# A change to a kernel

A Trainium2 kernel in raw Bass. Each change is traced through the code before it is run; then its result is given, and at the end why.

## The inputs

From the reference program:

~~~python
D_MODEL = 1024
BATCH = 1
SEQ = 256
DEPTH = 2
HEAD_DIM = 64
HGRN_WIDTH = D_MODEL // 4
HGRN_HEADS = HGRN_WIDTH // HEAD_DIM
HGRN_KEY_DIM = HEAD_DIM
HGRN_VAL_DIM = HEAD_DIM
HGRN_KEY_WIDTH = HGRN_HEADS * HGRN_KEY_DIM
HGRN_CHUNK = 64
ATTN_WIDTH = 3 * D_MODEL // 8
ATTN_HEADS = ATTN_WIDTH // HEAD_DIM
DILATED_PAIRS = ((128, 1), (512, 4), (2048, 16))
ATTN_BLOCK = 128
NUM_BUCKETS = 32
MAX_DISTANCE = 2048
SSM_WIDTH = D_MODEL - HGRN_WIDTH - ATTN_WIDTH
SSM_HEADS = SSM_WIDTH // HEAD_DIM
SSM_GROUPS = 2
SSM_STATE = 128
SSM_CONV = 4
SSM_CHUNK = 64
SSM_CONV_CH = SSM_WIDTH + 2 * SSM_GROUPS * SSM_STATE
MIX_WIDTH = HGRN_WIDTH + ATTN_WIDTH + SSM_WIDTH
IN_SIZES = (HGRN_KEY_WIDTH, HGRN_KEY_WIDTH, HGRN_WIDTH, HGRN_WIDTH, ATTN_WIDTH, ATTN_WIDTH, ATTN_WIDTH, SSM_WIDTH, SSM_CONV_CH, SSM_HEADS)
IN_COLS = 2 * HGRN_KEY_WIDTH + 2 * HGRN_WIDTH + 3 * ATTN_WIDTH + SSM_WIDTH + SSM_CONV_CH + SSM_HEADS
PEER_HEADS = 8
PEER_NKEYS = 128
PEER_DKEY = 128
def setup_inputs(seed=0):
    out = dict(first_inputs(seed))
    for name, value in second_inputs(seed + 1).items():
        if name != "x":
            out[name + "_2"] = value
    return out
def setup_inputs(seed=0):
    import zlib
    import numpy as np
    out = dict(_drawn_inputs(seed))
    spreads = {}
    factors = {'hgrn_norm_w': 5.056,
     'q_norm_w': 8.0,
     'k_norm_w': 8.0,
     'rel_bias': 2.783,
     'ssm_d': 4.402,
     'ffn_norm_w': 8.0,
     'ret_gn_2': 8.0,
     'sg_ln_2': 8.0,
     'norm_xa_2': 8.0,
     'norm_mem_2': 8.0,
     'norm_ffn_2': 3.745,
     'final_norm_2': 2.852}
    for name, (base, spread) in spreads.items():
        noise = np.random.default_rng([zlib.crc32(name.encode()), seed]).standard_normal(out[name].shape)
        drawn = base * np.exp(spread * noise) if base else spread * noise
        out[name] = jnp.asarray(drawn.astype(out[name].dtype))
    for name, factor in factors.items():
        out[name] = (out[name] * factor).astype(out[name].dtype)
    return out
~~~

## The kernel

This version passes the check below. Parts that the changes do not touch are left out, as marked.

~~~python
from collections import defaultdict
from contextlib import ExitStack, contextmanager
import numpy as np
import concourse.bass as bass
from concourse import mybir
ALU = mybir.AluOpType
ACT = mybir.ActivationFunctionType
AX = mybir.AxisListType
F32 = mybir.dt.float32
F32R = mybir.dt.float32r
U32 = mybir.dt.uint32
F16 = mybir.dt.float16
I32 = mybir.dt.int32
P = 128
T = 256
D = 1024
TT = T // P
KD = D // P
DEPTH = 2
# ... lines 20 to 31 left out
NKEYS, TOPK, PEER_HEADS = 128, 16, 8
# ... lines 33 to 37 left out
BLOCKS = NKEYS // 2
GROUP = 8
GROUPS_OF_TOKENS = T // GROUP
GATE_BANKS = (0, 1, 2, 3)
GATE_SCALE = 2.0 ** 14
FEW = GROUP // 2
SUMS = T // FEW
STAGES = 4
GATES = T * NKEYS // 2
HELD = BLOCKS // 2
# ... lines 48 to 50 left out
LEAD = HELD // 2 - 2
GATE_SPLIT = [LEAD, LEAD + 1]
QUARTER = [5 + s for s in range(SUMS)]
LATE_BY = [sum(QUARTER[2 * n + 1] <= 4 * i + 4 for n in range(GROUPS_OF_TOKENS)) for i in range(HELD - LEAD)]
LATE_BY[-1] = GROUPS_OF_TOKENS
LEAD_SPLIT = [1, 2, 3, 5, 6, 8, 9, 10, 12, 13]
LEAD_LOADS = [2, 0, 1, 3, 5, 4, 6, 7, 8, 9, 10, 12, 11, 13, *GATE_SPLIT]
LEAD_PLACE = {0: (1, 0), 1: (0, 1), 2: (0, 0), 3: (1, 1)}
for _n, _b in enumerate(LEAD_LOADS[4:]):
    LEAD_PLACE[_b] = LEAD_PLACE[_n]
# ... lines 61 to 66 stand in the diff
HELD_SLOTS = 4
BACK = {15 + 2 * k: k for k in range(8)}
IN2 = 3 * 256 + 2 * 256 + 2 * 512 + 512 + 3 * D
RET_HEADS, RET_V = 4, 128
# ... lines 71 to 79 left out
FRONT = [(j, n) for j, block in enumerate(HYBRID_BLOCKS[:8]) for n in range(2 if block[4] == 256 else 4)] + MIX_ORDER
QUERY_ORDER = [(10, 0), (10, 1), (11, 0), (11, 1), (10, 2), (10, 3), (11, 2), (11, 3)]
FRONT += QUERY_ORDER
FRONT_SLOTS = 6
EARLY, LATE = range(4), range(4, CONV_TILES)
HI_SLOTS, RAW_SLOTS, CHUNK_SIZE = 4, 8, 1024
# ... lines 86 to 138 left out
COLUMNS = {"w_in": IN1, "w_out": D, "peer_w_query": D, "w_in_2": IN2, "w_a_out_2": D, "w_b_out_2": D, "w_c_out_2": D,
# ... lines 140 to 158 left out
    def __init__(self, before=None):
        self.known = before
        self.marks, self.per, self.turns, self.semaphores = {}, {}, {}, {}
class Program:
# ... lines 163 to 165 left out
    def count(self, name=None, stream=None):
        counted = stream or self.own_name
        self.counts[counted] += 1
        if name:
            name = self.named(name)
            assert name not in self.steps.marks, name
            self.steps.marks[name] = (counted, [(loop, base[counted]) for loop, _, base in self.path],
                                      self.counts[counted])
        return self.steps.semaphores[counted], 16 if stream else 1
# ... lines 175 to 221 left out
    def at(self, name, back=0):
        if self.steps.known is None:
            return self.steps.semaphores["dma_start"], 1
        marks = self.steps.known.marks
        if self.named(name) in marks:
            return self.value(*marks[self.named(name)], back)
        last = [f"{name}@hybrid{DEPTH - 1}"]
        return self.value(*marks[next(k for k in (name, *last) if k in marks)], back)
# ... lines 230 to 257 left out
        at = 2 * (T + P) + REL + n * P
# ... lines 259 to 262 left out
        at = h * (T + P)
# ... lines 264 to 266 left out
    at = 4 * (T + P)
# ... lines 268 to 273 left out
def build(nc, dram, out, steps):
    ctx = ExitStack()
    with ctx:
        def sb(name, shape, dt=F32):
            return ctx.enter_context(nc.sbuf_tensor(name, shape, dt))
# ... lines 279 to 282 left out
        with nc.sbuf_tensor("h_t", [P, KD, T], F32) as HT:
            pass
        HT_LO = sb("h_t_lo", [P, KD, T], F32R)
        with nc.sbuf_tensor("ring_lo", [P, RAW_SLOTS, CHUNK_SIZE], F32R) as RAW_LO:
            pass
# ... lines 288 to 295 stand in the diff
        HPAR = sb("hybrid_params", [P, N_HYBRID])
        LB = sb("lower", [P, 16])
        STAT = sb("stat", [P, 128])
# ... lines 299 to 305 stand in the diff
        with ExitStack() as second:
            second.enter_context(nc.sbuf_tensor("before_ya", [P, 3 * 512], F32))
            YA_HI = second.enter_context(nc.sbuf_tensor("ya_hi", [P, 2, T], F32R))
        GELU = sb("gelu", [P, 2, 512])
        COEF_HI, COEF_LO = sb("coef_hi", [P, 2, 512], F32R), sb("coef_lo", [P, 2, 512], F32R)
        KEYS = sb("keys", [P, P])
        with nc.sbuf_tensor("out_lo", [P, OUT_SLOTS, D], F32R) as OUT_LO:
            pass
        with nc.sbuf_tensor("hot_second1", [P, GROUP, 2, P], F16) as HOT2_ODD:
            pass
        sb("odd_room", [P, 2 * GROUP * P])
        with nc.sbuf_tensor("hk_first", [P, T, 2], F16) as HK_FIRST, nc.sbuf_tensor("hk_second", [P, T, 2], F16) as HK_SECOND, \
                nc.sbuf_tensor("gate_parts", [P, 2, T, 2], F16) as PARTS:
            pass
        sb("parts_room", [P, 4 * T])
        HOT2 = (HOT2_EVEN, HOT2_ODD)
        with nc.sbuf_tensor("arena", [P, 32768 + STAGES * GROUP * 64], F32) as ARENA:
            pass
        with ExitStack() as second:
            def over(name, shape, dt=F32R):
                return second.enter_context(nc.sbuf_tensor(name, shape, dt))
# ... lines 327 to 330 left out
            W_HI = over("w_hi", [P, HI_SLOTS, CHUNK_SIZE])
# ... lines 332 to 335 left out
        with nc.sbuf_tensor("held_lo", [P, HELD, 512], F32R) as HELD_LO:
            pass
        with nc.sbuf_tensor("before_gate_hi", [P, 17 * 512], F32), nc.sbuf_tensor("gate_hi0", [P, D], F32R) as GATE_HI0, \
                nc.sbuf_tensor("lead_x_hi", [P, KD, T], F32R) as LEAD_X_HI, nc.sbuf_tensor("lead_x_lo", [P, KD, T], F32R) as LEAD_X_LO, \
                nc.sbuf_tensor("first_hi", [P, 2, D], F32R) as FIRST_HI:
            pass
        DOWN_HI, DOWN_LO = sb("down_hi", [P, 2, 2 * D], F32R), sb("down_lo", [P, 2, 2 * D], F32R)
        UP_HI, UP_LO = sb("up_hi", [P, 2, 2 * D], F32R), sb("up_lo", [P, 2, 2 * D], F32R)
        with nc.sbuf_tensor("held_hi", [P, HELD_SLOTS, 512], F32R) as HELD_HI:
            pass
        with nc.sbuf_tensor("gate_hi1", [P, D], F32R) as GATE_HI1, nc.sbuf_tensor("gate_hi2", [P, D], F32R) as GATE_HI2:
# ... lines 347 to 408 left out
        packed, at = [], 0
# ... lines 410 to 465 left out
        def front_hi(j, n):
            slot = FRONT.index((j, n)) % FRONT_SLOTS
            k, w = front_shape(j)
            return (OUT_LO, OUT_HI)[slot // 3][:, slot % 3, 0:k * w].rearrange("p (k w) -> p k w", w=w)
        def split_block(sp, l, j, n):
# ... lines 471 to 474 left out
            k, cols, slot = front_shape(j)[0], COLUMNS[name], 4 * (j % 2) + n
            ap = bass.AP(tensor=dram[name].tensor, offset=l * (D * cols) + k * n * P * cols + c0,
                         ap=[[cols, P], [P * cols, k], [1, w]])
            sp.e.dma_start(front_raw(j, n, RAW), ap).then_inc(*sp.count(f"h{j}c{n}_in", f"dma_w{slot}"))
        def front_high(a, *chunks):
            for j, n in chunks:
# ... lines 481 to 484 left out
                a.e.activation(front_hi(j, n), front_raw(j, n, RAW), ACT.Copy).then_inc(*a.count(f"h{j}c{n}_hi"))
        def front_low(v, *chunks):
            for j, n in chunks:
                v.e.wait_ge(*v.at(f"h{j}c{n}_hi"))
                v.e.tensor_tensor(front_raw(j, n, RAW_LO), front_raw(j, n, RAW), front_hi(j, n).bitcast(F32), ALU.subtract) \
                    .then_inc(*v.count(f"h{j}c{n}_lo"))
        def front_chunk(pe, j, n, tag, x, free=()):
# ... lines 492 to 496 left out
            hi, lo = front_hi(j, n), front_raw(j, n, RAW_LO)
            last = KD // k - 1
            if j in (0, 4, 5, 10, 11):
                for c in range(-(-w // P)):
                    cw = min(P, w - c * P)
                    for kc in range(k):
                        for i, (y, z) in enumerate(((hi, x[0]), (hi, x[1]), (lo, x[0]))):
                            m = pe.e.matmul(PS[0:cw, 2 * (j % 2) + c // 2, (c % 2) * T:(c % 2 + 1) * T],
                                            y[:, kc, c * P:c * P + cw], z[:, k * n + kc, :],
                                            start=n == 0 and c % 2 == 0 and kc == 0 and i == 0,
                                            stop=n == last and kc == k - 1 and i == 2, skip_group_check=True)
            else:
                for t in range(TT):
                    o = slice(t * P, (t + 1) * P)
                    for kc in range(k):
                        for i, (z, y) in enumerate(((x[0], hi), (x[0], lo), (x[1], hi))):
                            m = pe.e.matmul(PS[:, 2 * (j % 2) + t, 0:w], z[:, k * n + kc, o], y[:, kc, :],
                                            start=n == 0 and kc == 0 and i == 0, stop=n == last and kc == k - 1 and i == 2)
# ... lines 515 to 521 stand in the diff
                return (GATE_HI0, GATE_HI1, GATE_HI2)[(2 * (b - LEAD) + j) % 3][:, :]
# ... lines 523 to 528 stand in the diff
                n = 2 * (b - LEAD) + j - 3
                return f"act_half{LEAD + n // 2}{n % 2}" if n >= 0 else "h11_mm"
            n = 2 * LEAD_SPLIT.index(b) + j - LEAD_SLOTS
            return f"act_half{LEAD_SPLIT[n // 2]}{n % 2}" if n >= 0 else "h11_mm"
        def lead_raw(b, j, of):
            slot, part = LEAD_PLACE[b]
            return of[:, 4 * slot + 2 * part + j, :]
        def lead_high(a, b, js=(0, 1)):
            a.e.wait_ge(*a.at(f"down_in{b}"))
            for j in js:
                a.e.wait_ge(*a.at(lead_slot_free(b, j)))
                a.e.activation(lead_slot(b, j), lead_raw(b, j, RAW), ACT.Copy).then_inc(*a.count(f"lead_hi{b}{j}"))
        def lead_low(e, b, j):
            e.e.wait_ge(*e.at(f"lead_hi{b}{j}"))
            e.e.tensor_tensor(lead_raw(b, j, RAW_LO), lead_raw(b, j, RAW), lead_slot(b, j).bitcast(F32), ALU.subtract) \
                .then_inc(*e.count(f"lead_lo{b}{j}"))
        def lead_lows(p, sort):
            p.e.wait_ge(*p.at(sort))
            for b, j in LOWS[sort]:
                lead_low(p, b, j)
        def place_taken(b):
            users = [i for i in LOADS[:LOADS.index(b)] if LEAD_PLACE[i] == LEAD_PLACE[b]]
            slot, part = LEAD_PLACE[b]
            return f"act_mm{users[-1]}" if users else f"h{10 + slot}c{2 * part + 1}_mm"
        def held_block(sp, b, l):
            slot, part = LEAD_PLACE[b]
            ap = bass.AP(tensor=dram["peer_down"].tensor, offset=l * (NKEYS * NKEYS * D) + b * (2 * P * D),
                         ap=[[D, P], [P * D, 2], [1, D]])
            view = RING[:, slot, 2 * D * part:2 * D * (part + 1)].rearrange("p (j n) -> p j n", j=2)
            sp.e.dma_start(view, ap).then_inc(*sp.count(f"down_in{b}", f"dma_{'up' if part else 'down'}{slot}"))
        def peer_block(sp, which, b, slot, l, name=None):
            n = 2 * D
            if which == "down":
                ap = bass.AP(tensor=dram["peer_down"].tensor, offset=l * (NKEYS * NKEYS * D) + b * (2 * P * D),
                             ap=[[D, P], [P * D, 2], [1, D]])
                view = RING[:, slot, 0:n].rearrange("p (j n) -> p j n", j=2)
            else:
                ap = bass.AP(tensor=dram["peer_up"].tensor, offset=l * (NKEYS * NKEYS * D) + b * (2 * D),
# ... lines 567 to 572 stand in the diff
            early, late = s * FEW * 64, late_stage(s // 2) + s % 2 * FEW * 64
            whole = ARENA[:, early:early + 1]
            return bass.AP(tensor=whole.tensor, offset=whole.offset,
                           ap=[whole.ap[0], [late - early, 2], [64, FEW], [1, 64]])
        def gate_sums(s):
            return PS[:, GATE_BANKS[s % len(GATE_BANKS)], :].rearrange("p (k h n) -> p h k n", k=FEW, h=2)
        def raw(which, slot):
            return RING[:, slot, 0:2 * D] if which == "down" else RING[:, slot, 2 * D:4 * D]
        def act_bank(b):
            return 4 + b % 2
        def act_of(b):
            return ARENA[:, GATES + 512 * b:GATES + 512 * (b + 1)]
        def out_slot(b, j):
            return (2 * b + j) % OUT_SLOTS
        def out_slot_free(b, j):
            n = 2 * b + j - OUT_SLOTS
            return f"out_mm{n // 2}{n % 2}"
        def held_slot(b):
            return HELD_HI[:, b % HELD_SLOTS, :]
        def up_raw(b, j):
            return RING[:, b % 2, (2 + j) * D:(3 + j) * D]
# ... lines 594 to 603 left out
        def enter_scaled(v, s, weight, t, half):
            v.e.wait_ge(*v.at(f"t{t}{half}@in{s}"))
            w = weight[:, 4 * half:4 * half + 4].unsqueeze(2).broadcast_to([P, 4, P])
            v.e.tensor_tensor(HT[:, 4 * half:4 * half + 4, t * P:(t + 1) * P],
                              PS[:, 4 + 2 * t + half, :].rearrange("p (k n) -> p k n", k=4), w, ALU.mult) \
                .then_inc(*v.count(f"m{t}{half}@in{s}"))
        def enter_high(a, s, half):
            for t in range(TT):
                o = (slice(None), slice(4 * half, 4 * half + 4), slice(t * P, (t + 1) * P))
                a.e.wait_ge(*a.at(f"m{t}{half}@in{s}"))
                a.e.activation(HT_HI[o], HT[o], ACT.Copy).then_inc(*a.count(f"h{t}{half}@in{s}"))
        def enter_low(v, s, t, half):
            o = (slice(None), slice(4 * half, 4 * half + 4), slice(t * P, (t + 1) * P))
            v.e.wait_ge(*v.at(f"h{t}{half}@in{s}"))
            v.e.tensor_tensor(HT_LO[o], HT[o], HT_HI[o].bitcast(F32), ALU.subtract).then_inc(*v.count(f"l{t}{half}@in{s}"))
# ... lines 619 to 677 left out
        def hybrid_params(p, l):
            p.e.dma_start(HPAR[:, :], bass.AP(tensor=dram["hybrid_par"].tensor, offset=l * (P * N_HYBRID),
                                              ap=[[N_HYBRID, P], [1, N_HYBRID]])) \
                .then_inc(*p.count(None, "dma_params"))
            p.e.dma_start(KEYS[:, :], bass.AP(tensor=dram["sub_keys"].tensor, offset=l * (P * P),
                                              ap=[[P, P], [1, P]])).then_inc(*p.count(f"params@in{l}", "dma_params"))
        def hybrid_pool(p):
            for l in p.layers("hybrid", DEPTH):
# ... lines 686 to 688 left out
                if l == 0:
                    p.e.wait_ge(*p.at("bias_out"))
                    p.e.dma_start(HANK, bass.AP(tensor=bias_rows.tensor, offset=0,
# ... lines 692 to 702 left out
                    p.e.wait_ge(*p.at("bias_ready"))
                    p.e.dma_start(bias_full, BIAS).then_inc(*p.count("bias_kept", "dma_bias_out"))
                p.e.wait_ge(*p.at("key_mm11"))
                p.e.wait_ge(*p.mine())
# ... lines 707 to 712 stand in the diff
                    p.e.dma_start(KEYS[:, 0:KD], bass.AP(tensor=dram["second_par"].tensor, offset=SECOND_PARAMS["norm_mix"][0],
                                                         ap=[[N_SECOND, P], [1, KD]])) \
                        .then_inc(*p.count(f"params@in{DEPTH}", "dma_params"))
        def hybrid_scalar(a, l):
# ... lines 717 to 719 left out
            if l == 0:
                a.e.wait_ge(*a.at("bias_mm@in0"))
                a.e.activation(ONE[0:AT_HEADS, 0:REL], PS[0:AT_HEADS, 3, 0:REL], ACT.Copy).then_inc(*a.count("bias_sb@in0"))
# ... lines 723 to 790 left out
            for s in (0, 64):
                a.e.activation(grams[s:s + 32, :, :, s + 32:s + 64],
                               PS[s:s + 32, 6:8, :].rearrange("p i (n t) -> p i n t", t=P)[:, :, :, s + 32:s + 64],
                               ACT.Copy).then_inc(*a.count("merge32" if s else None))
# ... lines 795 to 809 left out
            a.e.activation(HEADS, PS[:, 4, :], ACT.Copy).then_inc(*a.count())
# ... lines 811 to 841 left out
            for n in range(5):
                a.e.wait_ge(*a.at(f"pt{n}"))
                w = min(4, 18 - 4 * n) * P
                a.e.activation(PT.rearrange("p h k t -> p (h k t)")[:, n * 512:n * 512 + w], PS[:, PROB_BANKS[n], 0:w],
                               ACT.Copy).then_inc(*a.count(f"pt{n}_ev"))
# ... lines 847 to 877 left out
            a.e.activation(LEAD_X_HI[:, :, :], HT[:, :, :], ACT.Copy).then_inc(*a.count("lead_ht_hi"))
            lead_high(a, 0)
            for t in range(TT):
                for group in range(2):
                    a.e.wait_ge(*a.at(f"key_mm{t}{group}"))
                    for c in range(2):
                        to = SC[:, t, :, :].rearrange("p (h c) n -> p h c n", c=2)[:, 4 * group:4 * group + 4, c, :]
                        a.e.activation(to, PS[:, 4 - 4 * t + 2 * c + group, :].rearrange("p (h n) -> p h n", h=4), ACT.Copy) \
                            .then_inc(*a.count(f"key_ev{t}" if c and group else None))
                if t == 0:
                    lead_high(a, LEAD_SPLIT[0])
            def act_out(b):
                a.e.wait_ge(*a.at(f"act_mm{b}"))
                a.e.activation(act_of(b), PS[:, act_bank(b), :], ACT.Gelu_apprx_tanh).then_inc(*a.count(f"act_ev{b}"))
            lead_high(a, LEAD_SPLIT[1])
# ... lines 893 to 898 stand in the diff
                    lead_high(a, LEAD + 1, (0,))
                act_out(b)
                if b == LEAD - 3:
                    a.e.wait_ge(*a.at("best_off"))
                    a.e.activation(BESTV, OFF, ACT.Exp).then_inc(*a.count("best_exp"))
            def gates_out(s):
                if s // 2 >= STAGES and s % 2 == 0:
                    a.e.wait_ge(*a.at(f"late_out{s // 2 - STAGES}"))
                a.e.wait_ge(*a.at(f"sum{s}"))
                a.e.activation(gates_of(s), gate_sums(s), ACT.Copy, scale=1.0 / GATE_SCALE).then_inc(*a.count(f"gates{s}"))
            def acts_out(s):
# ... lines 910 to 933 stand in the diff
                    a.e.wait_ge(*a.at(out_slot_free(b, j)))
                a.e.activation(OUT_HI[:, out_slot(b, j), :], up_raw(b, j), ACT.Copy).then_inc(*a.count(f"up_hi{b}{j}"))
            def held_high(b):
                up_high(b, 0)
                if b < STAGES:
                    a.e.wait_ge(*a.at(f"late_out{GROUPS_OF_TOKENS - STAGES + b}"))
# ... lines 940 to 942 left out
                a.e.activation(held_slot(b), act_of(b), ACT.Copy).then_inc(*a.count(f"held_hi{b}"))
                up_high(b, 1)
            held_high(0)
            for b in range(LEAD, HELD):
                if 4 * (b - LEAD) + 3 > QUARTER[SUMS - 2]:
                    act_out(b)
# ... lines 949 to 956 stand in the diff
                    a.e.wait_ge(*a.at(f"down_in{HELD + slot}"))
                    high("down", slot, f"down_hi_first{slot}")
            a.e.wait_ge(*a.at("up_first0"))
            a.e.wait_ge(*a.at(f"out_mm{HELD - 5}1"))
            high("up", 0, "up_hi_first")
            def gelu(b, name):
                a.e.activation(GELU[:, b, :], PS[:, 4 + b, :], ACT.Gelu_apprx_tanh).then_inc(*a.count(name))
            def coef_high(b, name):
                a.e.activation(COEF_HI[:, b, :], GELU[:, b, :], ACT.Copy).then_inc(*a.count(name))
            a.e.wait_ge(*a.at("act_in_first"))
            with a.loop("peer", BLOCKS // 4 - 1):
# ... lines 968 to 977 left out
                high("up", 1, "up_hi1")
# ... lines 979 to 1003 left out
        def hybrid_tensor(pe, l):
# ... lines 1005 to 1219 left out
            def act_quarter(b, q):
# ... lines 1221 to 1224 left out
                for kc in range(4 * first, 4 * first + 4):
                    m = pe.e.matmul(PS[:, act_bank(b), j * T:(j + 1) * T],
                                    lead_raw(b, j, RAW)[:, kc * P:(kc + 1) * P], HT[:, kc, :],
                                    start=kc == 0, stop=kc == KD - 1)
                if q == 3:
                    m.then_inc(*pe.count(f"act_mm{b}"))
            def passes_quarter(b, q):
                j, first = divmod(q, 2)
                if q == 0:
                    pe.e.wait_ge(*pe.at("key_ev0" if b < 2 else f"act_ev{b - 2}"))
                if first == 0:
                    pe.e.wait_ge(*pe.at(f"lead_lo{b}{j}"))
# ... lines 1237 to 1243 stand in the diff
                    m.then_inc(*pe.count(f"act_half{b}{j}"))
# ... lines 1245 to 1251 stand in the diff
            for b in range(LEAD):
                if b == 0:
                    pe.e.wait_ge(*pe.at("lead_ht_lo"))
                for q in range(4):
# ... lines 1256 to 1263 left out
            for n in range(4 * (HELD - LEAD)):
                act_part(LEAD + n // 4, n % 4)
                for s in range(SUMS):
                    if QUARTER[s] == n:
                        sums(s)
            for b in range(HELD):
                for j in range(2):
                    pe.e.wait_ge(*pe.at(f"held_lo{b}"))
                    pe.e.wait_ge(*pe.at(f"up_lo{b}{j}"))
                    for t in range(TT):
                        o = slice(j * T + t * P, j * T + (t + 1) * P)
                        hi, lo = held_slot(b)[:, o], HELD_LO[:, b, o]
                        for half in range(2):
                            c = slice(half * 512, (half + 1) * 512)
                            w_hi, w_lo = OUT_HI[:, out_slot(b, j), c], OUT_LO[:, out_slot(b, j), c]
# ... lines 1279 to 1312 left out
            pe.e.wait_ge(*pe.at("ht_lo"))
# ... lines 1314 to 1345 left out
        def lower_bounds(v):
# ... lines 1347 to 1355 left out
            v.e.tensor_tensor(LB[:, 10:12], LB[:, 6:8], LB[:, 6:8], ALU.subtract).then_inc(*v.count())
            v.e.tensor_tensor(LB[:, 12:14], LB[:, 6:8], LB[:, 8:10], ALU.add).then_inc(*v.count())
            v.e.wait_ge(*v.mine())
            v.e.tensor_tensor(LB[:, 12:14], LB[:, 12:14], LB[:, 6:8], ALU.subtract).then_inc(*v.count())
            v.e.wait_ge(*v.at("bias_mm@in0"))
        def hybrid_vector(v, l):
# ... lines 1362 to 1685 left out
            v.e.tensor_tensor(HT[:, :, :], HT[:, :, :], ROOT.unsqueeze(1).broadcast_to([P, KD, T]), ALU.mult).then_inc(*v.count("ht"))
# ... lines 1687 to 1700 left out
            def hot(n):
                at = n * GROUP
                pairs = NUMBERS[:, :].rearrange("p (a b) -> p a b", b=2).unsqueeze(1).broadcast_to([P, GROUP, P // 2, 2])
                def each(ap):
                    return ap.unsqueeze(2).broadcast_to([P, GROUP, P // 2, 2])
                def paired(ap):
                    return ap.rearrange("p j (a b) -> p j a b", b=2)
                v.e.tensor_tensor(paired(MASK[:, n % 2, :, :]), pairs, each(HK_SECOND[:, at:at + GROUP, :]), ALU.is_equal) \
# ... lines 1709 to 1711 left out
                v.e.tensor_tensor(paired(HOT1[:, n % 2, :, :]), pairs, each(HK_FIRST[:, at:at + GROUP, :]), ALU.is_equal) \
                    .then_inc(*v.count())
                v.e.wait_ge(*v.at(f"mask{n}"))
                for part in range(2):
                    v.e.tensor_tensor(paired(HOT2[n % 2][:, :, part, :]), paired(MASK[:, n % 2, :, :]),
                                      each(PARTS[:, part, at:at + GROUP, :]), ALU.mult) \
# ... lines 1718 to 1722 left out
                    .then_inc(*v.count(f"fold{n}"))
                for k in range(1, w):
                    v.mark(f"fold{n + k}")
            for n in range(GROUPS_OF_TOKENS):
# ... lines 1727 to 1732 stand in the diff
                v.e.wait_ge(*v.at(f"up_hi{b}{j}"))
                v.e.tensor_tensor(OUT_LO[:, out_slot(b, j), :], up_raw(b, j),
                                  OUT_HI[:, out_slot(b, j), :].bitcast(F32), ALU.subtract) \
                    .then_inc(*v.count(f"up_lo{b}{j}"))
            def low(which, slot, name):
                hi, lo = (DOWN_HI, DOWN_LO) if which == "down" else (UP_HI, UP_LO)
                v.e.tensor_tensor(lo[:, slot, :], raw(which, slot), hi[:, slot, :].bitcast(F32), ALU.subtract) \
                    .then_inc(*v.count(name))
            def held_low(b):
                up_low(b, 0)
                v.e.wait_ge(*v.at(f"held_hi{b}"))
                v.e.tensor_tensor(HELD_LO[:, b, :], act_of(b), held_slot(b).bitcast(F32), ALU.subtract) \
                    .then_inc(*v.count(f"held_lo{b}"))
                up_low(b, 1)
            held_low(0)
            fold(1, 1)
            for b in range(HELD):
                if b + 1 < HELD:
# ... lines 1751 to 1760 stand in the diff
                    low("down", slot, f"down_lo_first{slot}")
            v.e.wait_ge(*v.at("up_hi_first"))
            low("up", 0, "up_lo_first")
            v.e.wait_ge(*v.at(f"late_in{len(BACK) - 1}"))
            def coef(b, n2, name):
                act = GELU[:, b, :].rearrange("p (j t) -> p j t", j=2)
                v.e.tensor_tensor(act, act, G[:, :, bass.ds(n2, 2)].rearrange("p t j -> p j t"), ALU.mult) \
                    .then_inc(*v.count(name))
            def coef_low(b, name):
                v.e.tensor_tensor(COEF_LO[:, b, :], GELU[:, b, :], COEF_HI[:, b, :].bitcast(F32), ALU.subtract) \
                    .then_inc(*v.count(name))
            with v.loop("peer", BLOCKS // 4 - 1) as i:
                for b in range(2):
# ... lines 1774 to 1780 left out
                    low("up", 1 - b, f"up_lo{1 - b}")
            for b in range(2):
                v.e.wait_ge(*v.at(f"gelu_last{b}"))
                coef(b, NKEYS // 2 - 4 + 2 * b, f"coef_last{b}")
# ... lines 1785 to 1797 left out
        def top_keys(v, t):
# ... lines 1799 to 1863 left out
            v.e.tensor_tensor(U1, C, ROW, ALU.subtract).then_inc(*v.count())
# ... lines 1865 to 1897 left out
            v.e.tensor_scalar(KEPT, KEPT, NKEYS - 1, None, ALU.bitwise_and).then_inc(*v.count())
# ... lines 1899 to 1941 left out
        def split_scalar(a, g):
# ... lines 1943 to 1945 left out
            a.e.activation(W_HI[:, g % HI_SLOTS, :], RAW[:, g % RAW_SLOTS, :], ACT.Copy).then_inc(*a.count(f"c{g}_hi"))
        def split_vector(v, g):
            v.e.wait_ge(*v.at(f"c{g}_hi"))
            v.e.tensor_tensor(RAW_LO[:, g % RAW_SLOTS, :], RAW[:, g % RAW_SLOTS, :],
                              W_HI[:, g % HI_SLOTS, :].bitcast(F32), ALU.subtract).then_inc(*v.count(f"c{g}_lo"))
        def wide(ap):
            return ap.rearrange("p k t -> p (k t)")
        def norm_squares(a, tag, ready, only=None, to=SCR):
# ... lines 1954 to 2036 left out
        def add_half(v, name, bank, half, last, first=None, rooted=False):
            for t in range(TT):
                v.e.wait_ge(*v.at(first if first and t == 0 else last))
# ... lines 2040 to 2084 left out
        def second_scalar(a):
# ... lines 2086 to 2103 left out
            def mem_high(l, ready):
                for t, half in PIECES:
                    o = (slice(None), slice(4 * half, 4 * half + 4), slice(t * P, (t + 1) * P))
                    a.e.wait_ge(*a.at(ready(t, half)))
                    a.e.activation(MT_HI[o], MT[o], ACT.Copy).then_inc(*a.count(f"mt{l}_h{t}{half}"))
            for l in range(DEPTH):
# ... lines 2110 to 2145 left out
                for j in MIXED:
# ... lines 2147 to 2158 left out
                    if j == 13:
                        a.e.wait_ge(*a.at(f"conv{l}"))
                        a.e.activation(YA_HI[:, :, :], YA, ACT.Copy).then_inc(*a.count(f"ya{l}_hi"))
                    if j == 14:
                        upto(l, "s", 13, 3)
                        for t in range(TT):
                            o = (slice(None), slice(0, 4), slice(t * P, (t + 1) * P))
                            a.e.wait_ge(*a.at(f"rr{l}_m{t}"))
                            a.e.activation(BRANCH_HI[o], RT[o], ACT.Copy).then_inc(*a.count(f"rr{l}_h{t}"))
# ... lines 2168 to 2277 left out
        def second_tensor(pe):
            HEAD_IN = (HT_HI, HT_LO)
            def channels(key, bank, x=HEAD_IN, free=(), between=None):
# ... lines 2281 to 2284 left out
                hi, lo = chunk_view(g, 256, W_HI[:, g % HI_SLOTS, :]), chunk_view(g, 256, RAW_LO[:, g % RAW_SLOTS, :])
# ... lines 2286 to 2294 left out
            def tokens(key, bank, k0, first, last, x=HEAD_IN, free=(), first_half=None):
# ... lines 2296 to 2299 left out
                hi, lo = chunk_view(g, 512, W_HI[:, g % HI_SLOTS, :]), chunk_view(g, 512, RAW_LO[:, g % RAW_SLOTS, :])
# ... lines 2301 to 2534 left out
        def branch(pe, l, tag, half, n, bank, first, last, x, free):
# ... lines 2536 to 2539 left out
            hi, lo = chunk_view(g, 512, W_HI[:, g % HI_SLOTS, :]), chunk_view(g, 512, RAW_LO[:, g % RAW_SLOTS, :])
# ... lines 2541 to 2547 left out
        def second_vector(v):
# ... lines 2549 to 2557 left out
            def center(tag, src, dst, n, at):
# ... lines 2559 to 2573 left out
                for i in range(n):
                    v.e.tensor_scalar(dst(i), src(i), MER[:, 0, 640 + 2 * i:641 + 2 * i],
                                      STAT[:, sd + i:sd + i + 1], ALU.subtract, ALU.mult).then_inc(*v.count())
# ... lines 2577 to 2600 left out
            for l in range(DEPTH):
# ... lines 2602 to 2732 left out
                for t in range(TT):
                    o = (slice(None), slice(0, 4), slice(t * P, (t + 1) * P))
                    v.e.wait_ge(*v.at(f"rr{l}_h{t}"))
                    v.e.tensor_tensor(BRANCH_LO[:, 2:6, t * P:(t + 1) * P], RT[o], BRANCH_HI[o].bitcast(F32),
                                      ALU.subtract).then_inc(*v.count(f"rr{l}_l{t}"))
# ... lines 2738 to 2757 left out
                def merged_low(half, *key):
                    upto(l, *key)
                    for t in range(TT):
                        o = (slice(None), slice(4 * half, 4 * half + 4), slice(t * P, (t + 1) * P))
                        v.e.wait_ge(*v.at(f"mg{l}_h{t}{half}"))
                        v.e.tensor_tensor(HT_LO[o], PS[:, MERGE_BANKS[half] + t, :].rearrange("p (k n) -> p k n", k=4),
                                          HT_HI[o].bitcast(F32), ALU.subtract).then_inc(*v.count(f"mg{l}_l{t}{half}"))
# ... lines 2765 to 2868 left out
        def _(eng):
            sp = Program(eng, "sync", steps)
            eng.dma_start(X[:, :, :], dram["x"].rearrange("b (t p) d -> p (b t) d", p=P)) \
                .then_inc(*sp.count(None, "dma_start"))
            eng.dma_start(COMMON[:, :], dram["common"]).then_inc(*sp.count("start_in", "dma_start"))
            eng.dma_start(PHASE[0:BUCKETS, 0:REL], dram["hybrid_const"][0:BUCKETS, 2 * (T + P):2 * (T + P) + REL]) \
                .then_inc(*sp.count(None, "dma_const"))
            eng.dma_start(STAT[0:BUCKETS, 0:AT_HEADS], dram["rel_bias"]).then_inc(*sp.count(None, "dma_const"))
            eng.dma_start(LB[:, 0:4], dram["lower_bounds"]).then_inc(*sp.count("bias_in", "dma_const"))
            for l in sp.layers("hybrid", DEPTH):
                for j in range(len(HYBRID_BLOCKS)):
# ... lines 2880 to 2882 left out
                    if j == 1:
                        sp.e.wait_ge(*sp.at("bias_mm@in0"))
                        sp.e.wait_ge(*sp.at("hybrid_start"))
                        sp.e.dma_start(PHASE[:, 0:N_HYBRID_CONST], dram["hybrid_const"]) \
                            .then_inc(*sp.count("phase_in", "dma_const"))
                n = len(HYBRID_BLOCKS)
                for b in LOADS:
# ... lines 2890 to 2899 stand in the diff
                        sp.e.dma_start(late_gates[:, n * GROUP * 64:(n + 1) * GROUP * 64], ARENA[:, late_stage(n):late_stage(n) + GROUP * 64]) \
                            .then_inc(*sp.count(f"late_out{n}", f"dma_late{n % STAGES}"))
# ... lines 2902 to 2910 stand in the diff
                            sp.e.wait_ge(*sp.at(f"fold{HELD - 1}"))
                            for late in range(GROUPS_OF_TOKENS - STAGES, GROUPS_OF_TOKENS):
                                sp.e.wait_ge(*sp.at(f"late_out{late}"))
                        sp.e.dma_start(ARENA[:, k * n:(k + 1) * n], late_gates[:, k * n:(k + 1) * n]) \
                            .then_inc(*sp.count(f"late_in{k}", "dma_back"))
                for b in range(2):
                    sp.e.wait_ge(*sp.at(f"up_lo{HELD - 2 + b}1"))
                    peer_block(sp, "up", HELD + b, b, l, f"up_first{b}")
                sp.e.wait_ge(*sp.at("down_lo_first0"))
                with sp.loop("peer", BLOCKS // 4 - 1) as i:
                    for b in range(2):
                        sp.e.wait_ge(*sp.at(f"down_lo{b}", back=1))
                        peer_block(sp, "down", i * 2 + (BLOCKS // 2 + 2 + b), b, l, f"down{b}")
                    sp.e.wait_ge(*sp.at("up_lo0", back=1))
                    peer_block(sp, "up", i * 2 + (BLOCKS // 2 + 2), 0, l, "up0")
                    sp.e.wait_ge(*sp.at("up_lo1"))
                    peer_block(sp, "up", i * 2 + (BLOCKS // 2 + 3), 1, l, "up1")
# ... lines 2928 to 2945 left out
        def _(eng):
# ... lines 2947 to 2954 left out
            a.e.activation(SCR[:, 0, :], SCR[:, 0, :], ACT.Copy, scale=STAT[:, 54:55]).then_inc(*a.count("result0"))
# ... lines 2956 to 3014 left out
def kernel(**inputs):
# ... lines 3016 to 3018 left out
    def program(steps):
        nc = bacc.Bacc("TRN2", target_bir_lowering=False, num_devices=1, dynamic_dma_scratch_size=4096)
        dram = {k: nc.dram_tensor(f"in_{k}", v.shape, F32, kind="ExternalInput").ap() for k, v in arrays.items()}
# ... lines 3022 to 3029 left out
~~~

## The check

Each version is built for the chip and then run in the instruction-level simulator with its race detector on. The run must end, and the outputs must be finite and agree with the reference within bounds. A version can fail by a data race, a semaphore race, a deadlock, NaN or inf, wrong values, a read of memory that it has not written, or a refusal by the build. The simulator fills memory that was never written with NaN and refuses most reads of bytes that still belong to an earlier tile. The race detector takes semaphore waits and drains, with what follows from them, as order. Queue order serves between TensorE's matmuls and transposes, except in the row-tile case below; on another engine it does not order a compute instruction's write after an earlier compute instruction's read, whatever the distance. It also counts as data races, when nothing orders them, two engines on one PSUM bank and 32-partition quadrant, reads included; two matmuls from different row tiles of one tiling mode into one bank and quadrant; and two Pool instructions in which different Q7 cores both read or both write the same 16 partitions, the cores being counted from each operand's start partition. A wait on an engine's compute instruction covers its earlier compute instructions. Most reads of SBUF or PSUM bytes last written under another tensor's name are refused, padding included.

## Change 1, to the kernel above

~~~diff
--- before.py
+++ after.py
@@ -61,6 +61,8 @@
 LEAD_PLACE.update((b, (b % 2, 0)) for b in range(len(LEAD_LOADS), HELD + 2))
 LOADS = LEAD_LOADS + list(range(len(LEAD_LOADS), HELD + 2))
 LEAD_SLOTS = 5
+FIRST_TURN = GATE_SPLIT[-1] + 1
+OWN_X = FIRST_TURN + 2
 LOWS = {"sort_keys0": ((1, 0), (1, 1), (2, 0), (2, 1), (3, 0), (3, 1), (5, 0)), "sort_pairs0": ((5, 1), (6, 0), (6, 1)),
         "sort_keys1": ((8, 0), (8, 1), (9, 0), (9, 1), (10, 0), (10, 1), (12, 0)), "sort_pairs1": ((12, 1), (13, 0), (13, 1))}
 OUT_SLOTS = 3
@@ -288,8 +290,6 @@
         RING = sb("ring", [P, 2, 4096])
         RAW = RING[:, :, :].rearrange("p a (b n) -> p (a b) n", n=CHUNK_SIZE)
         COMMON = sb("common_sb", [P, N_COMMON])
-        with nc.sbuf_tensor("hot_second0", [P, GROUP, 2, P], F16) as HOT2_EVEN:
-            pass
         with nc.sbuf_tensor("h_t_expert", [P, KD, T], F32R) as HT_EXPERT:
             pass
         PHASE = sb("phase_sb", [P, max(N_PHASE_CONST, KD * T)])
@@ -299,7 +299,8 @@
         with nc.sbuf_tensor("one_hot", [P, 3072], F32) as ONE:
             pass
         with nc.sbuf_tensor("hot_first", [P, 2, GROUP, P], F16) as HOT1, \
-                nc.sbuf_tensor("hot_mask", [P, 2, GROUP, P], F16) as MASK:
+                nc.sbuf_tensor("hot_mask", [P, 2, GROUP, P], F16) as MASK, \
+                nc.sbuf_tensor("hot_second0", [P, GROUP, 2, P], F16) as HOT2_EVEN:
             pass
         with nc.sbuf_tensor("out_hi", [P, OUT_SLOTS, D], F32R) as OUT_HI:
             pass
@@ -515,7 +516,25 @@
             m.then_inc(*pe.count(f"h{j}c{n}_mm"))
             if n == last:
                 pe.mark(f"h{j}_mm")
+        def turn_of(b, j):
+            return 2 * (b - FIRST_TURN) + j
+        def turn_slot(n):
+            if n == 1:
+                return GATE_HI1[:, :]
+            return (RAW_LO[:, 6, :], RAW_LO[:, 7, :], OUT_LO[:, 1, :])[(n - 2) % 3 if n else 2]
+        def turn_free(n):
+            if n == 0:
+                last = max(2 * i + j for i in range(len(LEAD_SPLIT)) for j in range(2) if (2 * i + j) % LEAD_SLOTS == 1)
+                return f"act_half{LEAD_SPLIT[last // 2]}{last % 2}"
+            if n == 1:
+                return f"act_half{LEAD}1"
+            if n < 4:
+                return f"act_mm{max(i for i in LEAD_LOADS if LEAD_PLACE[i] == (1, 1))}"
+            n -= 4 if n == 4 else 3
+            return f"act_half{FIRST_TURN + n // 2}{n % 2}"
         def lead_slot(b, j):
+            if b >= FIRST_TURN:
+                return turn_slot(turn_of(b, j))
             if b == 0:
                 return FIRST_HI[:, j, :]
             if b in GATE_SPLIT:
@@ -523,6 +542,8 @@
             n = (2 * LEAD_SPLIT.index(b) + j) % LEAD_SLOTS
             return (OUT_LO[:, n, :] if n < OUT_SLOTS else OUT_HI[:, n - OUT_SLOTS + 1, :])
         def lead_slot_free(b, j):
+            if b >= FIRST_TURN:
+                return turn_free(turn_of(b, j))
             if b == 0:
                 return "ht"
             if b in GATE_SPLIT:
@@ -567,6 +588,10 @@
                              ap=[[NKEYS * D, P], [1, n]])
                 view = RING[:, slot, n:2 * n]
             sp.e.dma_start(view, ap).then_inc(*sp.count(name, f"dma_{which}{slot}"))
+        def held_up(sp, l, b, j, landed):
+            ap = bass.AP(tensor=dram["peer_up"].tensor, offset=l * (NKEYS * NKEYS * D) + b * (2 * D) + j * D,
+                         ap=[[NKEYS * D, P], [1, D]])
+            sp.e.dma_start(up_raw(b, j), ap).then_inc(*sp.count(f"up_in{b}{j}", landed))
         def late_stage(n):
             return 32768 + (n % STAGES if n >= STAGES else n - STAGES) * GROUP * 64
         def gates_of(s):
@@ -707,6 +732,8 @@
                 p.e.tensor_tensor(LB[:, 15:16], COMMON[:, 0:1], COMMON[:, 0:1], ALU.add).then_inc(*p.count())
                 for sort in LOWS:
                     lead_lows(p, sort)
+                for b in range(FIRST_TURN, HELD):
+                    lead_low(p, b, 1)
                 if l + 1 < DEPTH:
                     hybrid_params(p, l + 1)
                 else:
@@ -893,6 +920,8 @@
             for b in range(LEAD):
                 if b in LEAD_SPLIT and b not in LEAD_SPLIT[-2:]:
                     lead_high(a, LEAD_SPLIT[LEAD_SPLIT.index(b) + 2])
+                if b == 5:
+                    a.e.activation(HT_EXPERT[:, :, :], HT[:, :, :], ACT.Copy).then_inc(*a.count("ht_hi"))
                 if b == LEAD - 2:
                     lead_high(a, LEAD)
                 if b == LEAD - 1:
@@ -910,24 +939,20 @@
                 for b in range(LEAD, HELD):
                     if (QUARTER[s - 1] if s else -1) < 4 * (b - LEAD) + 3 <= QUARTER[s]:
                         act_out(b)
-            for n in range(GROUPS_OF_TOKENS + 1):
-                if n >= 2:
-                    gates_out(2 * n - 3)
-                    acts_out(2 * n - 3)
-                if n == 0:
-                    lead_high(a, LEAD + 1, (1,))
-                if n == 0:
-                    acts_out(0)
-                if n:
-                    gates_out(2 * n - 2)
-                    if n > 1:
-                        acts_out(2 * n - 2)
-            gates_out(SUMS - 1)
+            lead_high(a, LEAD + 1, (1,))
+            lead_high(a, FIRST_TURN, (0,))
+            for s in range(SUMS):
+                gates_out(s)
+                if s < SUMS - 1:
+                    acts_out(s)
+                n = s // 2 + 1
+                if s % 2 == 0 and n < 2 * (HELD - FIRST_TURN):
+                    lead_high(a, FIRST_TURN + n // 2, (n % 2,))
             def high(which, slot, name):
                 to = DOWN_HI if which == "down" else UP_HI
                 a.e.activation(to[:, slot, :], raw(which, slot), ACT.Copy).then_inc(*a.count(name))
             def up_high(b, j):
-                a.e.wait_ge(*a.at(f"up_in{b}{j}" if b >= 2 else f"up_in{b}"))
+                a.e.wait_ge(*a.at(f"up_in{b}{j}" if b else "up_in0"))
                 if b < 2:
                     a.e.wait_ge(*a.at(f"sum{SUMS - 1}"))
                 if 2 * b + j >= OUT_SLOTS:
@@ -949,8 +974,6 @@
             for b in range(HELD):
                 if b + 1 < HELD:
                     held_high(b + 1)
-                if b == HELD - 10:
-                    a.e.activation(HT_EXPERT[:, :, :], HT[:, :, :], ACT.Copy).then_inc(*a.count("ht_hi"))
                 if b in (HELD - 7, HELD - 4):
                     slot = int(b == HELD - 4)
                     a.e.wait_ge(*a.at("out_mm151"))
@@ -1237,7 +1260,8 @@
                 hi, lo = lead_slot(b, j), lead_raw(b, j, RAW_LO)
                 for kc in range(4 * first, 4 * first + 4):
                     o = slice(kc * P, (kc + 1) * P)
-                    for n, (w, x) in enumerate(((hi, LEAD_X_HI), (hi, LEAD_X_LO), (lo, LEAD_X_HI))):
+                    x_hi, x_lo = (LEAD_X_HI, LEAD_X_LO) if b < OWN_X else (HT_EXPERT, HT_LO)
+                    for n, (w, x) in enumerate(((hi, x_hi), (hi, x_lo), (lo, x_hi))):
                         m = pe.e.matmul(PS[:, act_bank(b), j * T:(j + 1) * T], w[:, o], x[:, kc, :],
                                         start=kc == 0 and n == 0, stop=kc == KD - 1 and n == 2)
                 if first:
@@ -1245,7 +1269,9 @@
                 if q == 3:
                     pe.mark(f"act_mm{b}")
             def act_part(b, q):
-                if b == 0 or b in LEAD_SPLIT or b in GATE_SPLIT:
+                if b == 0 or b in LEAD_SPLIT or b >= LEAD:
+                    if b == OWN_X and q == 0:
+                        pe.e.wait_ge(*pe.at("ht_lo"))
                     passes_quarter(b, q)
                 else:
                     act_quarter(b, q)
@@ -1727,6 +1753,13 @@
                 hot(n)
                 if n == 0:
                     lead_low(v, LEAD + 1, 1)
+                if n == 1:
+                    v.e.wait_ge(*v.at("ht_hi"))
+                    v.e.wait_ge(*v.at(f"act_mm{max(b for b in range(1, LEAD) if b not in LEAD_SPLIT)}"))
+                    v.e.tensor_tensor(HT_LO[:, :, :], HT[:, :, :], HT_EXPERT[:, :, :].bitcast(F32), ALU.subtract) \
+                        .then_inc(*v.count("ht_lo"))
+                if n % 2 == 0:
+                    lead_low(v, FIRST_TURN + n // 2, 0)
             v.e.wait_ge(*v.at(f"gates{SUMS - 1}"))
             fold(0, 1)
             def up_low(b, j):
@@ -1751,10 +1784,6 @@
                     held_low(b + 1)
                 if 2 * b + 2 < HELD:
                     fold(2 * b + 2, 2)
-                if b == HELD - 10:
-                    v.e.wait_ge(*v.at("ht_hi"))
-                    v.e.tensor_tensor(HT_LO[:, :, :], HT[:, :, :], HT_EXPERT[:, :, :].bitcast(F32), ALU.subtract) \
-                        .then_inc(*v.count("ht_lo"))
                 if b in (HELD - 7, HELD - 4):
                     slot = int(b == HELD - 4)
                     v.e.wait_ge(*v.at(f"down_hi_first{slot}"))
@@ -2890,10 +2919,13 @@
                     sp.e.wait_ge(*sp.at(place_taken(b)))
                     held_block(sp, b, l)
                     if b == len(LEAD_LOADS) + 1:
-                        for slot in range(2):
-                            last = max(i for i in LEAD_LOADS if LEAD_PLACE[i] == (slot, 1))
-                            sp.e.wait_ge(*sp.at(f"act_mm{last}"))
-                            peer_block(sp, "up", slot, slot, l, f"up_in{slot}")
+                        last = max(i for i in LEAD_LOADS if LEAD_PLACE[i] == (0, 1))
+                        sp.e.wait_ge(*sp.at(f"act_mm{last}"))
+                        peer_block(sp, "up", 0, 0, l, "up_in0")
+                    if b == HELD:
+                        for j in range(2):
+                            sp.e.wait_ge(*sp.at(f"act_half{HELD - 2 + j}{1 - j}"))
+                            held_up(sp, l, 1, j, f"dma_w{6 + j}")
                     i = b - 2 - LEAD
                     for n in range(LATE_BY[i - 1] if i > 0 else 0, LATE_BY[i] if i >= 0 else 0):
                         sp.e.wait_ge(*sp.at(f"gates{2 * n + 1}"))
@@ -2902,9 +2934,7 @@
                 for b in range(2, HELD):
                     for j in range(2):
                         sp.e.wait_ge(*sp.at(f"up_lo{b - 2}{j}"))
-                        ap = bass.AP(tensor=dram["peer_up"].tensor, offset=l * (NKEYS * NKEYS * D) + b * (2 * D) + j * D,
-                                     ap=[[NKEYS * D, P], [1, D]])
-                        sp.e.dma_start(up_raw(b, j), ap).then_inc(*sp.count(f"up_in{b}{j}", f"dma_w{2 + 2 * (b % 2) + j}"))
+                        held_up(sp, l, b, j, f"dma_w{2 + 2 * (b % 2) + j}")
                     if b - 2 in BACK:
                         k, n = BACK[b - 2], GATES // len(BACK)
                         if k == 0:
~~~

### Trace

**Step 1: the hunks, in order.**
- Constants: HELD = 32 and LEAD = 14, so FIRST_TURN = 16 and OWN_X = 18.
- `hot_second0` moves from over `phase_sb` to the `one_hot`/`out_hi` bytes.
- `turn_of`, `turn_slot` and `turn_free` are new; `lead_slot` and `lead_slot_free` use them for b ≥ 16.
- `held_up` loads one half block of `peer_up`.
- Pool adds `lead_low(p, b, 1)` for b = 16..31.
- ACT copies HT to HT_EXPERT at lead block 5, not at held block 22.
- The ACT gate loop is rewritten with `lead_high` for the turns, and `up_high` takes `up_in1j`.
- PE runs three passes for every b ≥ 14, with HT_EXPERT/HT_LO from b = 18.
- DVE adds `ht_lo` at hot group 1 and `lead_low(.., 0)` at even groups; the old `ht_lo` goes.
- SP loads `up_in0` whole, and `up_in10`/`up_in11` at b = 32 on `dma_w6`/`dma_w7`.

**Step 2: the moved `hot_second0`.** HOT1 is 2·8·128·2 = 4096 bytes, MASK is 4096, HOT2_EVEN is 4096. Together they fill 12288, the size of `one_hot` (3072·4) and of OUT_HI (3 slots of 4096). HOT2_EVEN is therefore OUT_HI slot 2. The lead split writes `OUT_HI[:, n - OUT_SLOTS + 1]`, so n%5 == 4 is also slot 2. Its last user is n = 19, block 13, j = 1. Is `act_half131` known before `hot(0)` writes there? The waits before `hot` are in left-out lines, so this place stays undecided. Space does not grow.

**Step 3: turn slots and their frees.** By hand:
- n = 0 (16,0): OUT_LO[1]. The last lead user with index%5 == 1 is 16, block 12, j = 0. `turn_free` gives `act_half120`, which matches.
- n = 1 (16,1): GATE_HI1. GATE_SPLIT uses it for (14,1), and the free is `act_half141`. It matches.
- n = 2, 3 (block 17): RAW_LO 6 and 7, the bytes of ring place (1,1). Its lead users are 3, 7 and 12; the free is `act_mm12`.
- n = 4: OUT_LO[1], free `act_half160`. n = 5: RAW_LO 6, free `act_half170`. n = 6: `act_half171`. n = 7: OUT_LO[1], free `act_half180`, the user at n = 4.
- n = 29 (30,1): RAW_LO 6. n = 30 (31,0): RAW_LO 7. n = 31 (31,1): (31-2)%3 = 2, so OUT_LO[1].
Within the turns each overwrite waits for the right reader.

**Step 4: is OUT_LO[1] free of hot data?** `hot_second1` is 4096 bytes and covers OUT_LO slot 0. `odd_room` is 2048 fp32, 8192 bytes, so slot 1 is its unused half. HK_FIRST, HK_SECOND and PARTS start at slot 2. Slot 1 is not shared with hot data.

**Step 5: does the new HT_LO write destroy something live?** HT_LO lies on HT. PE's readers of HT after `ht` are the plain blocks 4, 7 and 11 (those of 1 to 13 not split). DVE waits for `ht_hi` and `act_mm11`; PE waited for `lead_ht_lo` before block 0, so reads of HT that feed it are covered. PE waits for `ht_lo` at b = 18, q = 0, and DVE issues it at hot group 1. The sums that block 17 needs lie earlier: block 18 starts at n = 16, where PE has already wanted sums up to s = 10. No cycle shows in this.

**Step 6: the up loads for block 1.** `up_raw(1, j)` is RING slot 1, piece 2 + j, which is RAW 6 + j. SP waits for `act_half{HELD - 2 + j}{1 - j}`: `act_half301` for piece 6 and `act_half310` for piece 7. Step 3 gives exactly these as last users. ACT waits by `up_in{b}{j}` for b ≥ 1, and both names exist. The single remaining `up_in0` goes to ring place (0,1), last used by block 15, and SP waits for `act_mm15`.

**Step 7: GATE_HI1 against `held_hi`.** They share an address. `held_high(0)` comes after the wait on `sum63`, and `act_half161` is far earlier on PE. A wait on a PE instruction covers its earlier ones, so this is ordered.

**Step 8: who next writes OUT_LO[1] after turn 31?** `out_slot(0, 1)` = 1. `up_low(0, 1)` on DVE writes `OUT_LO[:, out_slot(b, j), :]`, slot 1, and its only wait is `up_hi01`. The question is whether anything puts this after PE's reads of OUT_LO[1] for (31,1).
- PE: at n = 68, `act_part(31, 0)`, then `sums(63)`, since QUARTER[63] = 68. Then n = 69, 70, 71 are quarters 1, 2 and 3 of block 31. Quarters 2 and 3 read `hi = lead_slot(31, 1)` = OUT_LO[1] and end in `act_half311`. They lie after `sum63`.
- ACT: `up_high(0, 1)` waits for `up_in0` and `sum63`. The `out_slot_free` wait starts at 2b + j ≥ 3, so it does not apply. `held_high(0)` also waits for `late_out28`.
- SP: LATE_BY puts late 28 where 62 ≤ 4i + 4, i = 15, b = 31. By then SP has waited for `place_taken(31)` = `act_mm29`. That does not reach `act_half311`.
- ACT's `act_out(31)`, the wait for `act_mm31`, has 71 > 68, so `acts_out` skips it. It stands in the loop after `held_high(0)`.
- DVE: before `held_low(0)` come `gates63` and `fold(0, 1)`. `gates63` needs only `sum63`, and block 0's activation is early.
Lines 940 to 942 and part of `fold` are left out; what they need for block 0 is its own fold and activation. No printed wait orders the read before the write.

**Step 9: does the old code meet the same place?** In it, blocks 16 to 31 used plain passes without lead slots. OUT_LO[1] was last read by (12,0), well before `sum63`. The exposure is new.

**Step 10: the same check for the other last turns.** RAW 6 and 7 are closed in step 6. `lead_low` readers of the slots finish before PE's `lead_lo` wait. Only OUT_LO[1] has no wait for its last turn.

**Step 11: weighing.** The forecast is a data race: DVE's `up_low(0, 1)` write to OUT_LO[1] against PE's block 31, j = 1 matmuls, which follow `sum63` and which nothing printed makes DVE wait for. The unordered pair exists on every schedule. Overlap in time could also give wrong values, but the detector would report first. The undecided HOT2_EVEN bytes of step 2 would fail as the same kind.

Verdict before the run: it fails with a data race (chance of passing: 12 in 100).

### Result

The version failed with a data race.

~~~text
RaceCondition: Single-core race (core 0)
WRITE(out_lo) without proper synchronization with prior op READ(out_lo) which is Pool instruction #54, but this WRITE is only synchronized with Pool instructions through #53.
Prior Instruction I-1617 :  PL TensorTensor wait:S[scalar]>=307 out=[dt.float32r@ring_lo_set+5120:[[8192, 128], [1, 1024]]] in=[dt.float32@ring_set+5120:[[8192, 128], [1, 1024]], dt.float32@out_lo_set+1024:[[3072, 128], [1, 1024]]] op=AluOpType.subtract  update:S[pool]++1
Current Instruction I-22040 : DVE TensorTensor wait:S[scalar]>=314 out=[dt.float32r@out_lo_set+1024:[[3072, 128], [1, 1024]]] in=[dt.float32@ring_set+3072:[[8192, 128], [1, 1024]], dt.float32@out_hi_set+1024:[[3072, 128], [1, 1024]]] op=AluOpType.subtract  update:S[vector]++1
~~~

## Trying a fix

Step 8 found this write: `up_low(0, 1)`, I-22040, on `out_lo_set+1024`. The reader named is Pool's I-1617, `lead_low(31, 1)`, #54, on RAW 5. Waiting on PE's `act_half311`, which follows `lead_lo311`, orders the write after both Pool's and PE's reads.

~~~diff
--- before.py
+++ after.py
@@ -1777,4 +1777,6 @@
                 v.e.tensor_tensor(HELD_LO[:, b, :], act_of(b), held_slot(b).bitcast(F32), ALU.subtract) \
                     .then_inc(*v.count(f"held_lo{b}"))
+                if b == 0:
+                    v.e.wait_ge(*v.at(f"act_half{HELD - 1}1"))
                 up_low(b, 1)
             held_low(0)
~~~

`act_half311` ends PE's reads of OUT_LO[1], and PE waited for Pool's `lead_lo311` first, so one wait covers both. No deadlock appears: block 31 needs `act_ev29`, its load and its splits, all issued before held block 0, and PE asks for `held_lo0` only afterwards. No space is added. The residual risk is a fault that lies beyond this point of the run, among the new up loads or left-out lines. Chance of passing: 84 in 100.

The patched version passed the check.

The run confirms that the wait on `act_half311` orders the write, and that no further fault is found in the simulator; the patched version was not run on a chip. It is a cure and keeps the whole change. It gives up one overlap: DVE's `up_low(0, 1)` and what follows no longer run beside block 31's last quarters. ACT's `sum{SUMS - 1}` wait in `up_high` is another place to mend (not run).

## Why change 1 failed

The deciding rule is from the Trainium skill's architecture page: engines run in parallel and synchronise only through semaphores. Before the change, `up_high`'s wait for the last sum, passed on to DVE by `up_hi01`, covered the slot's last lead reader, block 12. A chip may be harmed too, since Pool or PE could read the low part of the up weights in place of block 31's high part (not run).

The trace in hindsight. The forecast was right. Step 8 decided it: the right write, slot and missing wait, but with PE's matmuls as reader. The message names Pool's read, which the same absent wait leaves open.

Step 10 passes over that read: "`lead_low` readers of the slots finish before PE's `lead_lo` wait" is true, yet DVE did not wait for anything on PE after that point, so the Pool read was open too.



Step 2 rested on left-out lines. The patched version keeps HOT2_EVEN there, so the checker accepts that placement.

To carry over. When staged data borrows a slot of a later ring, list every engine that reads its last turn, the one computing the low part included, and find the wait that puts the ring's first write to that slot after all of them. A wait on the engine that filled the slot does not by itself cover its readers; it covers them only where that engine has first waited for them.
